# A change to a kernel

A Trainium2 kernel in Tile. Each change is traced through the code before it is run; then its result is given, and at the end why.

## The inputs

From the reference program:

~~~python
D_MODEL = 1024
BATCH = 1
SEQ = 256
DEPTH = 2
N_META = 16
BLOCK = 128
PAD_LEN = BLOCK - N_META
EPS = 1e-6
NEG_INF = -1e30
N_BRANCH = 4
D_BRANCH = 256
FOX_HEADS = 4
FOX_DH = 64
MLA_HEADS = 4
MLA_NOPE = 64
MLA_ROPE = 32
MLA_DV = 64
MLA_Q_RANK = 192
MLA_KV_RANK = 128
ROPE_BASE = 10000.0
GDN_HEADS = 4
GDN_DK = 64
GDN_DV = 64
GDN_CONV = 4
GDN_CHUNK = 64
LRU_WIDTH = 256
LRU_BLOCKS = 4
LRU_CONV = 4
LRU_C = 8.0
D_FF = 2816
OFF_FOX_QKV = 0
OFF_FOX_F = OFF_FOX_QKV + 3 * FOX_HEADS * FOX_DH
OFF_MLA_CQ = OFF_FOX_F + FOX_HEADS
OFF_MLA_CKV = OFF_MLA_CQ + MLA_Q_RANK
OFF_MLA_KR = OFF_MLA_CKV + MLA_KV_RANK
OFF_GDN_QKV = OFF_MLA_KR + MLA_ROPE
OFF_GDN_A = OFF_GDN_QKV + GDN_HEADS * (2 * GDN_DK + GDN_DV)
OFF_GDN_B = OFF_GDN_A + GDN_HEADS
OFF_GDN_G = OFF_GDN_B + GDN_HEADS
OFF_LRU = OFF_GDN_G + GDN_HEADS * GDN_DV
N_IN = OFF_LRU + LRU_WIDTH
kernel_name = "hybrid_fox_mla_gdn_rglru_macaron"
~~~

The reference program's inputs, by name, type and shape:

~~~text
x: float32 [1, 256, 1024]
meta: float32 [16, 1024]
ln_ffn1: float32 [2, 1024]
ffn1_wi: float32 [2, 1024, 5632]
ffn1_wo: float32 [2, 2816, 1024]
ln_mix: float32 [2, 1024]
w_in: float32 [2, 1024, 2412]
fox_bf: float32 [2, 4]
mla_gq: float32 [2, 192]
mla_wq: float32 [2, 192, 384]
mla_gkv: float32 [2, 128]
mla_wkv: float32 [2, 128, 512]
gdn_conv: float32 [2, 4, 768]
gdn_alog: float32 [2, 4]
gdn_dtb: float32 [2, 4]
gdn_gon: float32 [2, 64]
lru_conv: float32 [2, 4, 256]
lru_conv_b: float32 [2, 256]
lru_wa: float32 [2, 4, 64, 64]
lru_ba: float32 [2, 256]
lru_wx: float32 [2, 4, 64, 64]
lru_bx: float32 [2, 256]
lru_lam: float32 [2, 256]
w_gate: float32 [2, 4, 1024, 1024]
b_gate: float32 [2, 4, 1024]
w_branch: float32 [2, 4, 256, 1024]
w_out: float32 [2, 1024, 1024]
ln_ffn2: float32 [2, 1024]
ffn2_wi: float32 [2, 1024, 5632]
ffn2_wo: float32 [2, 2816, 1024]
ln_final: float32 [1024]
~~~

## The kernel

This version passes the check below. Parts that the changes do not touch are left out, as marked.

~~~python
from contextlib import ExitStack
import numpy as np
import concourse.bass as bass
import concourse.tile as tile
from concourse import mybir
F32 = mybir.dt.float32
F32R = mybir.dt.float32r
BF16 = mybir.dt.bfloat16
AF = mybir.ActivationFunctionType
ALU = mybir.AluOpType
AX = mybir.AxisListType
P = 128
D = 1024
# ... lines 14 to 17 left out
NM = 16
T = NM + SEQ
L = 2
EPS = 1e-6
NEG = -1e30
TOK = [(0, 16), (16, 128), (144, 128)]
# ... lines 24 to 57 left out
class Prog:
# ... lines 59 to 75 left out
        self.ev = {}
# ... lines 77 to 90 left out
        self.ps = pool("ps", space=bass.MemoryType.PSUM)
# ... lines 92 to 133 left out
    def take_wait(self, c, kind, shape=None, dt=F32, name="t"):
        while not self.free[kind]:
            yield
        r = self.take(kind, shape, dt, name)
        c.t = max(c.t, r.t)
        return r
    def give(self, r, t):
        self.free[r.tag[0]].append((t, r.tag[1]))
    def const(self, shape, dt=F32, name="c"):
        n = self.name(name)
        return self.cst.tile(shape, dt, tag=n, name=n)
# ... lines 145 to 154 left out
    def V(self, c, op_, **kw):
        getattr(self.nc.vector, op_)(**kw)
        out = kw["out"]
        n = max(self._n(out), self._n(kw["in_"]) if "in_" in kw else 0)
        per = 6.4 if op_ == "reciprocal" else 1.042
        c.t = self._go("dve", c.t, 72 + n * per)
# ... lines 161 to 166 left out
        per = 2.15 if op_ == "tensor_tensor" else 3.4
# ... lines 168 to 174 left out
    def A(self, c, out, in_, func, **kw):
        self.tab(func)
        self.nc.scalar.activation(out=out, in_=in_, func=func, **kw)
        ptr = sum(1 for k in ("bias", "scale") if k in kw and not isinstance(kw[k], float))
        c.t = self._go("act", c.t, 95 + 93 * ptr + self._n(out) / 1.2)
    def pe_go(self, c, one, k, load, lag, tile=(128, 128)):
        if c.t != c.pe_out:
            c.pe_in = c.t
        s = max(self.clk["pe"], c.pe_in)
        if tile != self.pe_tile:
            s += 95.0
            self.pe_tile = tile
        if tile != (128, 128):
            one += load
        else:
            s = max(s, self.pe_last + load)
            one = max(one, load) if k > 1 else one
        self.pe_last = s + (k - 1) * one
        self.clk["pe"] = s + k * one
        c.t = c.pe_out = s + k * one + lag
    def mm(self, c, out, lhsT, rhs, start=True, stop=True, lag=True):
        self.nc.tensor.matmul(out, lhsT, rhs, start=start, stop=stop)
        n = self._n(rhs)
        k = 2 if lhsT.dtype == F32 else 1
        one = n * 0.4427 + 5.0 if lhsT.dtype == F32R else n * k / 2.4 + 3.0
        up = lambda x: 32 if x <= 32 else 64 if x <= 64 else 128
        m = self._n(lhsT)
        tile = (128, 128) if lhsT.dtype == F32R else (up(lhsT.shape[0]), up(m))
        self.pe_go(c, one, k, m / 1.2 + 5.0, 90.0 if stop and lag else 0.0, tile)
    def tr(self, c, out, in_):
        k = in_.shape[0]
        self.nc.tensor.transpose(out, in_, self.ident[:k, :k])
        self.pe_go(c, k * 2 / 2.4 + 3.0, 1, self._n(in_) / 1.2 + 5.0, 90.0, (128 if k > 64 else 64 if k > 32 else 32, 128))
# ... lines 208 to 240 left out
        for _ in range(200):
# ... lines 242 to 259 left out
    def finish(self, *cs):
        k = 0
        t0 = self.clk["pe"]
# ... lines 263 to 286 left out
        self.chunks.append(dict(segs=segs, kt=kt, stride=stride, tiles=tiles))
# ... lines 288 to 299 left out
            p += c["tiles"]
# ... lines 301 to 304 left out
    def stage(self):
# ... lines 306 to 308 left out
        kt, st = c["kt"], c["stride"]
# ... lines 310 to 322 left out
    def pump(self):
        while self.np_ < len(self.pieces):
# ... lines 325 to 342 left out
            src = self.staged[ci]
# ... lines 344 to 399 left out
    def setup(self):
        nc, i = self.nc, self.i
        c = Chain("setup")
        self.ident = self.const([P, P], F32, "ident")
        self.ones = self.const([P, P], F32, "ones")
        nc.gpsimd.memset(self.ones, 1.0)
        nc.gpsimd.affine_select(out=self.ident, in_=self.ones, pattern=[[1, P]], compare_op=ALU.is_equal,
                                fill=0.0, base=0, channel_multiplier=-1)
        self.eps = self.const([P, 1], F32, "eps")
        nc.gpsimd.memset(self.eps, EPS)
        self.g1 = self.const([P, L * KD], F32, "g1")
        rows = self.take("S", [L * KD, P], name="g1r")
        nc.scalar.dma_start(out=rows.ap, in_=i["ln_ffn1"].rearrange("l (k p) -> (l k) p", p=P))
        ps = self.take("px", name="g1p")
        c.t = 3500.0
        self.tr(c, ps[:, :L * KD], rows.ap)
# ... lines 416 to 418 left out
    def POOL(self, c, op_, *a, **kw):
        getattr(self.nc.gpsimd, op_)(*a, **kw)
        c.t = self._go("pool", c.t, 1000.0 if op_ == "dma_start" else 400.0)
    def setup_rows(self, c):
# ... lines 423 to 426 left out
        self.POOL(c, "memset", rows, 0.0)
        self.prow = {}
        r = 0
        def put(key, ap2):
# ... lines 431 to 434 left out
            while done < n:
# ... lines 436 to 438 left out
                self.POOL(c, "dma_start", out=rows[p:p + m, b, :ap2.shape[1]], in_=ap2[done:done + m])
# ... lines 440 to 449 left out
        for l in range(L):
            for x in range(2):
                yield "pool"
                self.POOL(c, "dma_start", out=rows[r:r + 1, 0, 64 * x:64 * x + 64], in_=i["gdn_gon"][l:l + 1])
# ... lines 454 to 463 left out
        self.pv = self.const([P, 2 * P], F32, "pv")
        c.t += 3000
        for b in range(2):
            ps = yield from self.take_wait(c, "px", name="pvp")
            yield "pe"
            self.tr(c, ps[:, :P], rows[:, b, :])
# ... lines 470 to 478 left out
    def setup2(self, c):
        nc, i = self.nc, self.i
        yield from self.setup_rows(c)
        bd = self.const([P, P], F32, "bd")
        yield "pool"
        self.POOL(c, "memset", bd, 0.0)
        yield "pool"
        self.POOL(c, "memset", bd[0:64, 0:64], 1.0)
        yield "pool"
        self.POOL(c, "memset", bd[64:128, 64:128], 1.0)
        self.bd = bd
        mf = self.const([P, P], F32, "mf")
        self.identb = self.const([P, P], BF16, "identb")
# ... lines 492 to 498 stand in the diff
        self.POOL(c, "affine_select", out=mf, in_=mf, pattern=[[-1, P]], compare_op=ALU.is_ge,
                                fill=NEG, base=0, channel_multiplier=1)
        yield "dve"
        self.V(c, "tensor_copy", out=self.maskq, in_=mf)
        mg = mf
        yield "pool"
        self.POOL(c, "memset", mg, 0.0)
        yield "pool"
# ... lines 507 to 524 stand in the diff
        self.mH = self.const([P, 1], F32, "mH")
        for b in range(4):
            s = slice(32 * b, 32 * b + 32)
            yield "pool"
            self.POOL(c, "affine_select", out=self.mL[s], in_=self.ones[s, 0:1], pattern=[[0, 1]], compare_op=ALU.is_ge,
                                    fill=0.0, base=15, channel_multiplier=-1)
            yield "dve"
            self.V(c, "tensor_copy", out=e32[s, 0, :], in_=self.ident[s, s])
            yield "dve"
            self.V(c, "tensor_copy", out=e32[s, 1, :], in_=st[s, s])
        yield "dve"
        self.V(c, "tensor_scalar", out=self.mH, in0=self.mL, scalar1=-1.0, scalar2=1.0, op0=ALU.mult, op1=ALU.add)
        self.eye16 = self.const([P, 16], F32, "eye16")
        self.st16 = self.const([P, 16], F32, "st16")
        for x, dst in ((0, self.eye16), (1, self.st16)):
            yield "dve"
            self.V(c, "tensor_scalar", out=dst, in0=e32[:, x, 0:16], scalar1=self.mL, scalar2=None, op0=ALU.mult)
            yield "dve"
            self.V(c, "scalar_tensor_tensor", out=dst, in0=e32[:, x, 16:32], scalar=self.mH, in1=dst, op0=ALU.mult,
# ... lines 544 to 553 stand in the diff
            yield "pool"
            self.POOL(c, "dma_start", out=self.rot[32 * b:32 * b + 32], in_=i["rot"])
        fb = self.const([P, 2 * L], F32, "fb")
        yield "pool"
        self.POOL(c, "memset", fb[96:108], 0.0)
        yield "pool"
        self.POOL(c, "dma_start", out=fb[96:100, 0:L], in_=i["fox_bf"].rearrange("l h -> h l"))
        yield "pool"
        self.POOL(c, "dma_start", out=fb[100:104, 0:L], in_=i["gdn_dtb"].rearrange("l h -> h l"))
        yield "pool"
        self.POOL(c, "dma_start", out=fb[100:104, L:2 * L], in_=i["gdn_alog"].rearrange("l h -> h l"))
        sg = self.const([P, 1], F32, "sg")
        yield "pool"
        self.POOL(c, "affine_select", out=sg[96:108], in_=self.ones[96:108, 0:1], pattern=[[0, 1]], compare_op=ALU.is_ge,
                                fill=-1.0, base=-4, channel_multiplier=1)
        yield "pool"
        self.POOL(c, "affine_select", out=sg[96:108], in_=sg[96:108], pattern=[[0, 1]], compare_op=ALU.is_ge,
                                fill=-1.0, base=7, channel_multiplier=-1)
        self.sg = sg
        self.fsb = self.const([P, L], F32, "fsb")
# ... lines 574 to 576 left out
        self.fco = self.const([P, L], F32, "fco")
        yield AF.Exp
        self.A(c, self.fco[96:108], fb[96:108, L:2 * L], AF.Exp)
# ... lines 580 to 582 left out
        cb = self.const([P, 2], F32, "cb")
        yield "pool"
        self.POOL(c, "memset", cb[:, 0:1], -LN8)
        yield "pool"
        self.POOL(c, "memset", cb[:, 1:2], -LN2H)
# ... lines 588 to 590 left out
        w = self.const([P, 3 * n], F32, "lw")
        yield "act"
        self.A(c, w[:, 0:n], lam, AF.Abs)
        yield AF.Exp
        self.A(c, w[:, n:2 * n], w[:, 0:n], AF.Exp, scale=-1.0)
        yield AF.Ln
        self.A(c, w[:, 0:n], w[:, n:2 * n], AF.Ln, bias=1.0)
# ... lines 598 to 600 left out
        self.V(c, "tensor_tensor", out=w[:, 0:n], in0=w[:, 0:n], in1=w[:, n:2 * n], op=ALU.add)
        self.lc4 = self.const([P, n], F32, "lc4")
# ... lines 603 to 608 left out
        self.wq = self.const([P, 2, 384], F32, "wq")
        self.wkv = self.const([P, 4 * P], F32, "wkv")
        yield "pool"
        self.POOL(c, "memset", self.wq[64:128, 1, :], 0.0)
        self.lw = self.const([P, 4, P], F32, "lruw")
        yield "pool"
        self.POOL(c, "memset", self.lw, 0.0)
        yield from self.small(c, 0)
    def small(self, c, l):
        i = self.i
        jobs = []
        for x, rows in ((0, slice(0, 128)), (1, slice(128, 192))):
            src = i["mla_wq"][l, rows].rearrange("p (h c) -> p h c", h=4)
            n = rows.stop - rows.start
            hd = lambda ap: ap.rearrange("p (h c) -> p h c", h=4)
            jobs.append((hd(self.wq[0:n, x, 0:256]), src[:, :, 0:64]))
            jobs.append((hd(self.wq[0:n, x, 256:384]), src[:, :, 64:96]))
        src = i["mla_wkv"][l].rearrange("p (h c) -> p h c", h=4)
        for x in range(2):
            jobs.append((self.wkv[:, 256 * x:256 * x + 256].rearrange("p (h c) -> p h c", h=4),
                         src[:, :, 64 * x:64 * x + 64]))
        for a, nm in enumerate(("lru_wa", "lru_wx")):
            for b in range(4):
                p0 = 64 * (b % 2)
                jobs.append((self.lw[p0:p0 + 64, 2 * a + b // 2, p0:p0 + 64], i[nm][l, b]))
        for o, src in jobs:
            yield "pool"
            self.POOL(c, "dma_start", out=o, in_=src)
    def begin(self):
        nc, i = self.nc, self.i
        xn = [self.take("L", [P, D], name="xn") for _ in range(2)]
        mt = self.take("L", [NM, D], name="mt")
# ... lines 641 to 647 left out
        nc.sync.dma_start(out=mt.ap, in_=i["meta"])
        for q in range(4):
            sl = slice(q * 256, q * 256 + 256)
            for b in range(2):
                nc.sync.dma_start(out=xn[b][:, sl], in_=i["x"][0, b * P:(b + 1) * P, sl])
# ... lines 653 to 667 left out
        def columns(q):
            for k in (2 * q, 2 * q + 1):
                c = Chain("x", 4500.0 + 1500 * q)
                ps = self.take("pm" if q == 1 else "px", name="xT")
                ks = slice(k * P, (k + 1) * P)
# ... lines 673 to 676 left out
        def group(q):
# ... lines 678 to 685 left out
            sl = slice(512 * (q % 2), 512 * (q % 2) + 512)
            src = wf[:, 512 * q:512 * q + 512]
# ... lines 688 to 768 left out
        ps = yield from self.take_wait(c, "px", name="nrm")
# ... lines 770 to 789 left out
        for after, j, ps, c in self.late:
# ... lines 791 to 794 left out
        ps = {}
# ... lines 796 to 833 left out
    def ffn(self, l, d, n0, nxt, last):
# ... lines 835 to 837 left out
        def slot(x):
            while len(slots) <= x:
                if len(packs) < (5 if last else self.NL):
                    pk = self.take("L", [P, 4, n], F32R, "act")
# ... lines 842 to 847 left out
        for i in range(11):
# ... lines 849 to 859 left out
            def after_u(j, ps, c, gs=gs):
                s, gc = gs[j]
# ... lines 862 to 902 left out
    def last_out(self, d, X):
# ... lines 904 to 920 left out
        for hf in range(2):
            ps = [self.take("pm", name="fo") for _ in range(2)]
            sl = slice(hf * 512, hf * 512 + 512)
# ... lines 924 to 1000 left out
    def mixer(self, l, d, n0, nxt):
        self.l, self.n0 = l, n0
        self.ev = {}
# ... lines 1004 to 1028 left out
        for item in d["seq"]:
            if item[0] == "g":
                _, b, q = item
# ... lines 1032 to 1043 left out
            else:
                _, b, q, bi = item
# ... lines 1046 to 1105 left out
        ps = {}
# ... lines 1107 to 1120 left out
        for q, ks in ((0, range(4)), (1, range(4)), (0, range(4, 6)), (0, (6, 7)), (1, range(4, 8)), (2, range(8)),
                      (3, range(8))):
# ... lines 1123 to 1137 left out
    def p_evac(self, nm, ps, c, n0=0):
        R = self.R
        if nm[:2] in ("fq", "fk"):
            dst = self.qa if nm[1] == "q" else self.ka
# ... lines 1142 to 1162 left out
        self.ev[nm] = c.t
    def conv(self, c, src, key, base, step, bias=None):
# ... lines 1165 to 1178 left out
    def put_y(self, c, b, k, src, dst0, n):
        yh, yl, _ = self.y[b, k]
# ... lines 1181 to 1197 left out
    def lru(self, c, k):
# ... lines 1199 to 1203 left out
        for a, key in enumerate(("lba", "lbx")):
            ps = yield from self.take_wait(c, "px", name="lg")
# ... lines 1206 to 1256 left out
    def attend_tile(self, c, b, ti, qt, kt, vm, vl, dk):
# ... lines 1258 to 1265 left out
        qs = slice(q0, q0 + P)
# ... lines 1267 to 1282 left out
        else:
            pr = yield from self.take_wait(c, "L", [P, 4, 276], name="pr")
# ... lines 1285 to 1320 left out
        ps = yield from self.take_wait(c, "px", name="pl")
# ... lines 1322 to 1338 left out
        h4 = lambda ap: ap.rearrange("p (h d) -> p h d", h=4)
# ... lines 1340 to 1344 left out
        ps = yield from self.take_wait(c, "px", name="ot")
# ... lines 1346 to 1366 left out
        ps = yield from self.take_wait(c, "px", name="vt")
# ... lines 1368 to 1374 left out
        ps = yield from self.take_wait(c, "px", name="vt")
# ... lines 1376 to 1389 left out
    def mla(self, c):
        l = self.l
        nc = self.nc
        yield from self.wait_ev(c, "cq1", "misc")
        cq1, misc = self.p["cq1"], self.p["misc"]
# ... lines 1395 to 1403 left out
        ps = yield from self.take_wait(c, "px", name="nq")
# ... lines 1405 to 1424 left out
        def rope(c, x, dst):
            q = slice(64, 96) if x.shape[0] == 32 else slice(0, P)
# ... lines 1427 to 1433 left out
            self.V(c, "tensor_tensor", out=dst, in0=x, in1=self.rot[q, 0, :], op=ALU.mult)
            yield "dve"
            self.V(c, "tensor_tensor", out=dst, in0=w[q, :T], in1=dst, op=ALU.add)
            self.give(w, c.t)
        def q_up(c, x):
            ps = yield from self.take_wait(c, "px", name="qu")
            s = slice(x * P, (x + 1) * P)
            yield "pe"
            self.mm(c, ps[:, :T], self.wq[:, 0, s], cq1[:, :T], True, False)
            self.mm(c, ps[:, :T], self.wq[:, 1, s], misc[:, :T], False, True)
# ... lines 1444 to 1458 left out
        def k_rope(c):
            w = yield from self.take_wait(c, "S", name="kr")
            yield from rope(c, misc[64:96, :T], w[64:96, :T])
            yield "act"
            self.A(c, kt[64:96, :, :], w[64:96, None, :T].to_broadcast([32, 4, T]), AF.Copy)
            self.give(w, c.t)
            self.ev["kr_done"] = c.t
# ... lines 1466 to 1476 left out
        ps = yield from self.take_wait(c, "px", name="nk")
        yield "pe"
        self.mm(c, ps[:, :T], self.ones, sq[:, :T])
        yield AF.Ln
        self.A(c, sq[:, :T], ps[:, :T], AF.Ln, scale=1.0 / 128, bias=self.eps)
        yield AF.Exp
        self.A(c, sq[:, :T], sq[:, :T], AF.Exp, scale=-0.5)
# ... lines 1484 to 1491 left out
        def kv_up(c, x):
# ... lines 1493 to 1499 left out
            elif x == 2:
                for y in range(2):
                    self.mm(c, ps[:, y * 256:(y + 1) * 256], ckv[:, NM + y * P:NM + (y + 1) * P], self.wkv[:, 256:512])
                yield "act"
                self.A(c, vm.ap.rearrange("p x d -> p (x d)"), ps.ap, AF.Copy)
            else:
                self.mm(c, ps[:, 0:256], ckv[:, 0:P], self.wkv[:, 256:512])
                vl = yield from self.v_left(c, ps)
                left.append(vl)
# ... lines 1509 to 1511 left out
        self.spawn("y1a", self.attend, 1, qt, kt, vm, left[0], 96, l == 0, t=c.t)
    def fab(self, c):
        l = self.l
        nc = self.nc
        yield from self.wait_ev(c, "misc")
# ... lines 1517 to 1525 stand in the diff
        self.ev["misc_z"] = c.t
        yield "act"
        self.A(c, e[q, :T], zs[q, :T], AF.Abs)
        yield AF.Exp
        self.A(c, e[q, :T], e[q, :T], AF.Exp, scale=-1.0)
        yield AF.Ln
        self.A(c, e[q, :T], e[q, :T], AF.Ln, bias=1.0)
        yield "dve"
        self.V(c, "scalar_tensor_tensor", out=sp[q, :T], in0=zs[q, :T], scalar=0.0, in1=e[q, :T], op0=ALU.max,
               op1=ALU.add)
        yield "dve"
        self.V(c, "tensor_scalar", out=lg[q, :T], in0=sp[q, :T], scalar1=self.fco[q, l:l + 1], scalar2=None,
               op0=ALU.mult)
# ... lines 1539 to 1546 stand in the diff
        for h in range(4):
# ... lines 1548 to 1616 stand in the diff
        o = yield from self.conv(c, self.p[nm], "gconv", self.l * 24 + base, 6)
        yield AF.Silu
        self.A(c, o[:, :T], o[:, :T], AF.Silu)
        self.cvt[nm] = o
        if nm[1] == "v":
            self.ev["n_" + nm] = c.t
# ... lines 1623 to 1628 left out
        ps = yield from self.take_wait(c, "px", name="l2")
# ... lines 1630 to 1634 left out
        self.A(c, sq[:, :T], ps[:, :T], AF.Ln, bias=self.eps)
        self.give(ps, c.t)
        yield AF.Exp
        if nm[1] == "q":
            self.A(c, sq[:, :T], sq[:, :T], AF.Exp, scale=-0.5, bias=self.cb[:, 0:1])
        else:
            self.A(c, sq[:, :T], sq[:, :T], AF.Exp, scale=-0.5)
# ... lines 1642 to 1644 left out
        self.ev["n_" + nm] = c.t
    def g_gate(self, c, k):
# ... lines 1647 to 1650 left out
        self.ev[f"sg{k}"] = c.t
    def g_qk(self, c):
        yield from self.wait_ev(c, "dec", "n_gk0", "n_gk1", "n_gq0", "n_gq1")
        QT = yield from self.take_wait(c, "L", [P, 8, P], name="QT")
        self.QT = QT
        for ti in (1, 2, 0):
# ... lines 1657 to 1674 stand in the diff
    def drop_dec(self, c):
        if self.dec_uses == 2:
            self.give(self.dec, max(c.t, self.ev["QT"]))
    def g_nat(self, c):
        yield from self.wait_ev(c, "ns", "n_gk0", "n_gk1", "n_gv0", "n_gv1")
        h4 = lambda ap: ap.rearrange("p (h d) -> p h d", h=4)
        self.kd, self.r = [], []
        for ti in range(3):
            a, n = TOK[ti]
            ps = yield from self.take_wait(c, "px", name="nat")
            yield "pe"
            for k in range(2):
                self.tr(c, ps[:n, k * P:(k + 1) * P], self.cvt[f"gk{k}"][:, a:a + n])
                self.tr(c, ps[:n, 256 + k * P:256 + (k + 1) * P], self.cvt[f"gv{k}"][:, a:a + n])
            kd = yield from self.take_wait(c, "S", [P, 256], name="kd")
            r = yield from self.take_wait(c, "S", [P, 256], name="r")
            yield "dve"
            self.V(c, "tensor_tensor", out=h4(kd[:n]), in0=h4(ps[:n, 0:256]),
                   in1=self.nsv(3, ti, n)[:, :, None].to_broadcast([n, 4, 64]), op=ALU.mult)
# ... lines 1694 to 1696 left out
            self.kd.append(kd)
            self.r.append(r)
            self.ev[f"nat{ti}"] = c.t
        for k in range(2):
            self.give(self.cvt[f"gv{k}"], c.t)
    def gdn(self, c):
        l = self.l
        nc = self.nc
        self.cvt = {}
        self.dec_uses = 0
        self.ncv = 0
        self.mt = yield from self.take_wait(c, "S", [16, 12, 16], name="mt")
        subs = [self.spawn("gp" + nm, self.g_prep, nm, base) for nm, base in
# ... lines 1710 to 1712 left out
        mt = self.mt
        AT = yield from self.take_wait(c, "L", [P, 8, P], name="AT")
        bc = yield from self.take_wait(c, "S", [P, 16, 12], name="bc")
        Xc = yield from self.take_wait(c, "S", [P, 16, 12], name="Xc")
        nc.gpsimd.memset(bc[:, :, 8:12], 0.0)
        yield from self.wait_ev(c, "dec", "n_gk0", "n_gk1")
        dec = self.dec
        kn = [self.cvt["gk0"], self.cvt["gk1"]]
        yield "act"
# ... lines 1722 to 1742 stand in the diff
            s = slice(32 * b, 32 * b + 32)
            o = bc[s, :, 0:8].rearrange("p i h -> p h i")
            yield "dve"
            self.V(c, "tensor_scalar", out=o, in0=AT[s, :, 32 * b:32 * b + 16], scalar1=self.mL[s], scalar2=None,
                   op0=ALU.mult)
            yield "dve"
            self.V(c, "scalar_tensor_tensor", out=o, in0=AT[s, :, 32 * b + 16:32 * b + 32], scalar=self.mH[s], in1=o,
                   op0=ALU.mult, op1=ALU.add)
        yield "dve"
        self.V(c, "tensor_copy", out=bc[0:16, :, 8:12].rearrange("p i h -> p h i"), in_=mt[:, 0:4, :])
        yield "dve"
        self.V(c, "tensor_tensor", out=bc.ap, in0=bc.ap, in1=self.st16[:, :, None].to_broadcast([P, 16, 12]),
# ... lines 1755 to 1758 left out
        for k in range(15, 0, -1):
# ... lines 1760 to 1764 left out
            self.V(c, "tensor_tensor", out=tmp[:, k:, :], in0=tmp[:, k:, :],
                   in1=bc[:, k:k + 1, :].to_broadcast([P, m, 12]), op=ALU.mult)
            yield "dve"
            self.V(c, "tensor_tensor", out=Xc[:, k:, :], in0=Xc[:, k:, :], in1=tmp[:, k:, :], op=ALU.add)
        self.give(bc, c.t)
        self.give(tmp, c.t)
        Xh = yield from self.take_wait(c, "S", [P, 8, 32], name="Xh")
        Tc = yield from self.take_wait(c, "S", [P, 8, 32], name="Tc")
        XM = yield from self.take_wait(c, "S", [16, 4, 16], name="XM")
        P1 = yield from self.take_wait(c, "S", [P, 8, 32], name="P1")
        xp = Xc[:, :, 0:8].rearrange("p i h -> p h i")
        yield "dve"
        self.V(c, "tensor_scalar", out=Xh[:, :, 0:16], in0=xp, scalar1=self.mL, scalar2=None, op0=ALU.mult)
        yield "dve"
        self.V(c, "tensor_scalar", out=Xh[:, :, 16:32], in0=xp, scalar1=self.mH, scalar2=None, op0=ALU.mult)
        fl = lambda r: r.ap.rearrange("p a b -> p (a b)")
        yield "dve"
        nc.vector.transpose(out=fl(Tc), in_=fl(Xh))
        c.t = self._go("dve", c.t, 340)
        sl = [slice(32 * b, 32 * b + 32) for b in range(4)]
# ... lines 1785 to 1792 stand in the diff
        self.give(ps, c.t)
# ... lines 1794 to 1801 stand in the diff
               op0=ALU.mult, op1=ALU.add)
        self.give(ps, c.t)
        yield "dve"
        nc.vector.transpose(out=fl(Tc), in_=fl(Xh))
        c.t = self._go("dve", c.t, 340)
# ... lines 1807 to 1810 left out
        def side(c):
# ... lines 1812 to 1814 left out
            for s in sl[:2]:
                yield "act"
                self.A(c, T64[s, :, s], Tc[s, :, :], AF.Copy)
            for s in sl:
                yield "act"
                self.A(c, XF[s, :, s], Xh[s, :, :], AF.Copy)
        sd = self.spawn("gside", side, t=c.t)
# ... lines 1822 to 1829 stand in the diff
        yield "act"
        self.A(c, P1[96:128], v[96:128], AF.Copy)
        self.give(ps, c.t)
# ... lines 1833 to 1844 stand in the diff
        self.V(c, "tensor_copy", out=T64[32:64, :, 0:32], in_=v[32:64])
        yield "act"
        self.A(c, XF[64:96, :, 96:128], v[64:96], AF.Copy)
        yield "dve"
        self.V(c, "tensor_copy", out=XF[0:32, :, 32:64], in_=v[0:32])
        self.give(ps, c.t)
        for r in (Xh, Tc, P1):
            self.give(r, c.t)
        ps = yield from self.take_wait(c, "px", name="p2")
        v = ps.ap.rearrange("p (h j) -> p h j", h=8)
        yield "pe"
        for hc in range(8):
            self.mm(c, v[64:128, hc, :], AT[0:64, hc, 64:128], T64[0:64, hc, :])
# ... lines 1858 to 1864 left out
        ps = yield from self.take_wait(c, "px", name="x2")
        v = ps.ap.rearrange("p (h j) -> p h j", h=8)
        yield "pe"
        for hc in range(8):
            self.mm(c, v[0:64, hc, :], P2[64:128, hc, :], XF[64:128, hc, 64:128])
        yield "dve"
        self.V(c, "tensor_copy", out=XF[0:64, 0:4, 64:128], in_=v[0:64, 0:4])
        yield "act"
        self.A(c, XF[0:64, 4:8, 64:128], v[0:64, 4:8], AF.Copy)
        self.give(ps, c.t)
        self.give(P2, c.t)
        self.give(AT, c.t)
# ... lines 1877 to 1903 stand in the diff
                x = XF[:, (ti - 1) * 4 + h, :] if ti else XM[:, h, :]
                self.mm(c, ps[:n, h * 64:(h + 1) * 64], x, r[:n, h * 64:(h + 1) * 64])
            yield "dve"
            self.V(c, "tensor_tensor", out=h4(r[:n]), in0=h4(ps[:n, 0:256]),
                   in1=self.nsv(4, ti, n)[:, :, None].to_broadcast([n, 4, 64]), op=ALU.mult)
            self.give(ps, c.t)
# ... lines 1910 to 1929 stand in the diff
                    self.Sold = S
                S = S2
            self.give(kd, c.t)
        while any(not x.done for x in outs):
            yield
        c.t = max([c.t] + [x.t for x in outs])
        for s in list(self.cvt.values())[:4] + [S, self.Sold, XM, XF, self.QT, mt, self.ns] + self.r:
            self.give(s, c.t)
        for k in range(2):
            self.give(self.p[f"gg{k}"], c.t)
    def gdn_out(self, c, ti, vnew, S):
        a, n = TOK[ti]
        h4 = lambda ap: ap.rearrange("p (h d) -> p h d", h=4)
# ... lines 1943 to 1959 stand in the diff
            x = self.QT[:, (ti - 1) * 4 + h, :] if ti else self.mt[:, 4 + h, :]
            self.mm(c, ps[:n, h * 64:(h + 1) * 64], x, vnew[:n, h * 64:(h + 1) * 64])
        yield "dve"
        if ti:
            self.V(c, "tensor_tensor", out=oq[:n], in0=oq[:n], in1=ps[:n, 0:256], op=ALU.add)
        else:
            self.V(c, "tensor_copy", out=oq[:n], in_=ps[:n, 0:256])
# ... lines 1967 to 1969 left out
        self.A(c, sq[:n, 0:256], oq[:n], AF.Square)
        yield "dve"
        self.V(c, "tensor_reduce", out=sq[:n, 256:260], in_=h4(sq[:n, 0:256]), axis=AX.X, op=ALU.add)
        yield AF.Ln
        self.A(c, sq[:n, 260:264], sq[:n, 256:260], AF.Ln, scale=1.0 / 64, bias=self.eps[:n])
        yield AF.Exp
        self.A(c, sq[:n, 264:268], sq[:n, 260:264], AF.Exp, scale=-0.5)
        yield "dve"
        self.V(c, "tensor_tensor", out=h4(oq[:n]), in0=h4(oq[:n]),
               in1=sq[:n, 264:268, None].to_broadcast([n, 4, 64]), op=ALU.mult)
        self.give(sq, c.t)
        ps = yield from self.take_wait(c, "px", name="ot")
        yield "pe"
        for k in range(2):
            self.tr(c, ps[:, k * P:k * P + n], oq[:n, k * P:(k + 1) * P])
        self.give(oq, c.t)
# ... lines 1986 to 1997 left out
    def build(self, nl=L, stop=None):
        plans = []
        for l in range(nl):
            lastl = l == L - 1
            n0 = NM if lastl else 0
            plans.append((self.plan_ffn(l, "ffn1_wi", "ffn1_wo", False), self.plan_mix(l, n0),
# ... lines 2004 to 2007 left out
        for l in range(nl):
            lastl = l == L - 1
            n0 = NM if lastl else 0
# ... lines 2011 to 2048 left out
~~~

## The check

Each version is built for the chip and then run in the instruction-level simulator with its race detector on. The run must end, and the outputs must be finite and agree with the reference within bounds. A version can fail by a data race, a semaphore race, a deadlock, NaN or inf, wrong values, a read of memory that it has not written, or a refusal by the build. The simulator fills memory that was never written with NaN and refuses most reads of bytes that still belong to an earlier tile. Tile gives a tile its slot at its first write; tiles of one tag take their slots in the order in which the code first writes them, while other ready work may be reordered; a deadlock over slots is found when the kernel is built.

## Change 1, to the kernel above

~~~diff
--- before.py
+++ after.py
@@ -492,7 +492,7 @@
         yield "dve"
         self.V(c, "tensor_copy", out=self.identb, in_=self.ident)
         self.maskq = self.const([P, P], BF16, "maskq")
-        self.maskk = self.const([P, P], BF16, "maskk")
+        self.maskk = self.const([P, T], BF16, "maskk")
         yield "pool"
         self.POOL(c, "memset", mf, 0.0)
         yield "pool"
@@ -507,18 +507,20 @@
         self.POOL(c, "affine_select", out=mg, in_=mg, pattern=[[1, P]], compare_op=ALU.is_ge,
                                 fill=NEG, base=0, channel_multiplier=-1)
         yield "dve"
-        self.V(c, "tensor_copy", out=self.maskk, in_=mg)
+        self.V(c, "tensor_copy", out=self.maskk[:, 0:NM], in_=mg[:, 0:NM])
+        for b in range(2):
+            yield "dve"
+            self.V(c, "tensor_copy", out=self.maskk[:, NM + b * P:NM + (b + 1) * P], in_=mg)
         st = self.const([P, P], F32, "st")
         yield "pool"
         self.POOL(c, "affine_select", out=st, in_=self.ones, pattern=[[1, P]], compare_op=ALU.is_gt,
                                 fill=0.0, base=0, channel_multiplier=-1)
         misc = self.const([P, 768], F32, "sel")
-        q = slice(96, 108)
         sel = misc[:, 0:512].rearrange("p (h c) -> p h c", h=4)
         o4 = self.ones[:, 0:1].to_broadcast([P, 4 * P]).rearrange("p (h c) -> p h c", h=4)
         yield "pool"
-        self.POOL(c, "affine_select", out=sel[q], in_=o4[q], pattern=[[-1, 4], [0, P]], compare_op=ALU.is_equal,
-                                fill=0.0, base=-4, channel_multiplier=1)
+        self.POOL(c, "affine_select", out=sel, in_=o4, pattern=[[-1, 4], [0, P]], compare_op=ALU.is_equal,
+                                fill=0.0, base=-36, channel_multiplier=1)
         self.sel = sel
         e32 = self.const([P, 2, 32], F32, "e32")
         self.mL = self.const([P, 1], F32, "mL")
@@ -544,10 +546,10 @@
                    op1=ALU.add)
         sel2 = misc[:, 512:768].rearrange("p (a c) -> p a c", a=2)
         yield "pool"
-        self.POOL(c, "affine_select", out=misc[q, 512:768].rearrange("p (h c) -> p h c", h=4),
-                                in_=self.ones[:, 0:1].to_broadcast([P, 256]).rearrange("p (h c) -> p h c", h=4)[q],
+        self.POOL(c, "affine_select", out=misc[:, 512:768].rearrange("p (h c) -> p h c", h=4),
+                                in_=self.ones[:, 0:1].to_broadcast([P, 256]).rearrange("p (h c) -> p h c", h=4),
                                 pattern=[[-1, 4], [0, 64]], compare_op=ALU.is_equal,
-                                fill=0.0, base=-4, channel_multiplier=1)
+                                fill=0.0, base=-68, channel_multiplier=1)
         self.sel2 = sel2
         self.rot = self.const([P, 2, T], F32, "rot")
         for b in range(4):
@@ -1517,9 +1519,11 @@
         q = slice(96, 108)
         misc = self.p["misc"]
         st = []
-        for _ in range(6):
+        for _ in range(5):
             st.append((yield from self.take_wait(c, "S", name="fab")))
-        zs, e, sp, lg, gc, eh = st
+        zs, e, sp, lg, pk = st
+        nc.gpsimd.memset(pk[:, :T], 0.0)
+        g, u, w = slice(32, 44), slice(64, 76), slice(0, 12)
         yield "dve"
         self.V(c, "tensor_scalar", out=zs[q, :T], in0=misc[q, :T], scalar1=self.sg[q], scalar2=self.fsb[q, l:l + 1],
                op0=ALU.mult, op1=ALU.add)
@@ -1539,8 +1543,39 @@
         yield
         for a, n in TOK:
             yield "dve"
-            self.V(c, "tensor_tensor_scan", out=gc[q, a:a + n], data0=self.ones[q, 0:1].to_broadcast([12, n]), data1=lg[q, a:a + n],
-                   initial=0.0, op0=ALU.mult, op1=ALU.add)
+            self.V(c, "tensor_tensor_scan", out=pk[g, a:a + n], data0=self.ones[q, 0:1].to_broadcast([12, n]),
+                   data1=lg[q, a:a + n], initial=0.0, op0=ALU.mult, op1=ALU.add)
+        yield AF.Exp
+        self.A(c, pk[u, :T], pk[g, :T], AF.Exp)
+        yield AF.Exp
+        self.A(c, pk[w, :T], lg[q, :T], AF.Exp)
+        for a, n in TOK:
+            yield "dve"
+            self.V(c, "tensor_scalar", out=e[g, a:a + n], in0=pk[g, a:a + n], scalar1=pk[g, a + n - 1:a + n],
+                   scalar2=-1.0, op0=ALU.subtract, op1=ALU.mult)
+        yield AF.Exp
+        self.A(c, pk[q, :T], e[g, :T], AF.Exp)
+        ps = yield from self.take_wait(c, "px", name="ns")
+        yield "pe"
+        for ti, (a, n) in enumerate(TOK):
+            self.tr(c, ps[:n, ti * P:(ti + 1) * P], pk[:, a:a + n])
+        for pr in range(2):
+            self.mm(c, ps[:, 384 + 3 * pr:387 + 3 * pr], self.sel2[:, pr, :], pk[:, 15:T:128])
+        ns = yield from self.take_wait(c, "S", name="ns")
+        for t0, k, m in ((1, 2, P), (0, 1, 16)):
+            src = ps[:m, t0 * P:(t0 + k) * P].rearrange("p (x c) -> p x c", c=32)
+            dst = ns[:m, t0 * 64:(t0 + k) * 64].rearrange("p (x c) -> p x c", c=16)
+            yield "dve"
+            self.V(c, "tensor_copy", out=dst[:, :, 4:12], in_=src[:, :, 4:12])
+            for x, o in ((0, 8), (1, 4)):
+                yield "dve"
+                self.V(c, "tensor_scalar", out=dst[:, x::4, 0:4], in0=src[:, x::4, o:o + 4], scalar1=-1.0,
+                       scalar2=None, op0=ALU.mult)
+        yield "dve"
+        self.V(c, "tensor_copy", out=ns[:, 192:198], in_=ps[:, 384:390])
+        self.give(ps, c.t)
+        self.ns = ns
+        self.ev["ns"] = c.t
         yield "dve"
         self.V(c, "tensor_tensor_scan", out=zs[96:100, :T], data0=self.ones[96:100, 0:1].to_broadcast([4, T]), data1=sp[96:100, :T],
                initial=0.0, op0=ALU.mult, op1=ALU.add)
@@ -1548,69 +1583,23 @@
             nc.gpsimd.dma_start(out=self.ka[64:65, h, :], in_=zs[96 + h:97 + h, :T])
         self.ev["ncum"] = c.t + 5000
         yield
-        eg, be = e, lg
-        for a, n in TOK:
-            yield "dve"
-            self.V(c, "tensor_scalar", out=eh[q, a:a + n], in0=gc[q, a:a + n], scalar1=gc[q, a + n - 1:a + n],
-                   scalar2=-1.0, op0=ALU.subtract, op1=ALU.mult)
-        yield AF.Exp
-        self.A(c, eg[q, :T], gc[q, :T], AF.Exp)
-        yield AF.Exp
-        self.A(c, be[q, :T], lg[q, :T], AF.Exp)
-        yield AF.Exp
-        self.A(c, eh[q, :T], eh[q, :T], AF.Exp)
-        yield
-        ps = yield from self.take_wait(c, "px", name="ns")
-        for ti, (a, n) in enumerate(TOK):
-            for x, src in enumerate((be, gc, eg, eh)):
-                o = ti * 48 + x * 12
-                yield "pe"
-                nc.tensor.transpose(ps[:n, o:o + 12], src[q, a:a + n], self.ident[q, 96:108])
-                self.pe_go(c, 13.0, 1, 107.0, 90.0)
-        for pr in range(2):
-            yield "pe"
-            self.mm(c, ps[:, 160 + 3 * pr:163 + 3 * pr], self.sel2[q, pr, :],
-                    eg[q, 15:T:128])
-        yield
-        ns = yield from self.take_wait(c, "S", name="ns")
-        for ti, m in ((0, 16), (1, P), (2, P)):
-            yield "dve"
-            self.V(c, "tensor_copy", out=ns[:m, ti * 48:ti * 48 + 48], in_=ps[:m, ti * 48:ti * 48 + 48])
-        yield "dve"
-        self.V(c, "tensor_copy", out=ns[:, 160:166], in_=ps[:, 160:166])
-        self.give(ps, c.t)
-        for ti, m in ((0, 16), (1, P), (2, P)):
-            b = ti * 48
-            yield "dve"
-            self.V(c, "tensor_scalar", out=ns[:m, b:b + 4], in0=ns[:m, b + 8:b + 12], scalar1=-1.0, scalar2=None,
-                   op0=ALU.mult)
-            yield "dve"
-            self.V(c, "tensor_scalar", out=ns[:m, b + 12:b + 16], in0=ns[:m, b + 16:b + 20], scalar1=-1.0,
-                   scalar2=None, op0=ALU.mult)
-        self.ns = ns
-        self.ev["ns"] = c.t
-        yield
         dec = yield from self.take_wait(c, "L", [P, 4, T], name="dec")
         for h in range(4):
             ps = yield from self.take_wait(c, "px", name="dc")
             yield "pe"
-            self.mm(c, ps[:, :T], self.sel[q, h, :], gc[q, :T], True, False)
-            for ti, (a, n) in enumerate(TOK):
-                yield "pe"
-                self.mm(c, ps[:, a:a + n], self.identb, self.maskk[:, :n], False, ti == 2)
-            yield
+            self.mm(c, ps[:, :T], self.sel[:, h, :], pk[:, :T], True, False)
+            self.mm(c, ps[:, :T], self.identb, self.maskk, False, True)
             for ti, (a, n) in enumerate(TOK):
                 yield AF.Exp
                 self.A(c, dec[:n, h, a:a + n], ps[:n, a:a + n], AF.Exp,
-                       bias=ns[:n, ti * 48 + 12 + h:ti * 48 + 13 + h])
+                       bias=ns[:n, ti * 64 + 16 + h:ti * 64 + 17 + h])
             self.give(ps, c.t)
-            yield
-        for s in st:
-            self.give(s, c.t)
+        for x in st:
+            self.give(x, c.t)
         self.dec = dec
         self.ev["dec"] = c.t
     def nsv(self, x, ti, n, h0=0, hs=4, step=1):
-        b = ti * 48 + (0, 12, 28, 40, 8)[x]
+        b = ti * 64 + (0, 16, 36, 52, 8)[x]
         return self.ns[:n, b + h0:b + h0 + (hs - 1) * step + 1:step]
     def g_prep(self, c, nm, base):
         yield from self.wait_ev(c, nm)
@@ -1657,18 +1646,16 @@
             if ti == 0 and self.l == L - 1:
                 continue
             a, n = TOK[ti]
-            for e in range(2):
-                ps = yield from self.take_wait(c, "px", name="kq")
-                p0 = 64 * e
-                v = ps[:, 0:256].rearrange("p (x i) -> p x i", x=2)
-                yield "pe"
-                for x in range(2):
-                    self.mm(c, v[:n, x, :n], self.cvt[f"gk{x}"][p0:p0 + 64, a:a + n],
-                            self.cvt[f"gq{x}"][p0:p0 + 64, a:a + n])
-                qd = QT[:, (ti - 1) * 4 + e:(ti - 1) * 4 + e + 3:2, :] if ti else self.mt[:, 4 + e:4 + e + 3:2, :]
-                yield "dve"
-                self.V(c, "tensor_tensor", out=qd, in0=v[:n, :, :n], in1=self.dec[:n, e::2, a:a + n], op=ALU.mult)
-                self.give(ps, c.t)
+            ps = yield from self.take_wait(c, "px", name="kq")
+            v = ps.ap.rearrange("p (h i) -> p h i", h=4)
+            yield "pe"
+            for h in range(4):
+                s = slice(64 * (h % 2), 64 * (h % 2) + 64)
+                self.mm(c, v[:n, h, :n], self.cvt[f"gk{h // 2}"][s, a:a + n], self.cvt[f"gq{h // 2}"][s, a:a + n])
+            qd = QT[:, (ti - 1) * 4:ti * 4, :] if ti else self.mt[:, 4:8, :]
+            yield "dve"
+            self.V(c, "tensor_tensor", out=qd, in0=v[:n, :, :n], in1=self.dec[:n, :, a:a + n], op=ALU.mult)
+            self.give(ps, c.t)
         self.ev["QT"] = c.t
         self.dec_uses += 1
         self.drop_dec(c)
@@ -1722,21 +1709,18 @@
         self.A(c, Xc.ap, self.eye16[:, :, None].to_broadcast([P, 16, 12]), AF.Copy)
         for ti in (1, 2, 0):
             a, n = TOK[ti]
-            for e in range(2):
-                ps = yield from self.take_wait(c, "px", name="kk")
-                p0 = 64 * e
-                v = ps[:, 0:256].rearrange("p (x i) -> p x i", x=2)
-                yield "pe"
-                for x in range(2):
-                    kk = kn[x][p0:p0 + 64, a:a + n]
-                    self.mm(c, v[:n, x, :n], kk, kk)
-                for x in range(2):
-                    h = e + 2 * x
-                    yield "dve"
-                    self.V(c, "scalar_tensor_tensor", out=AT[:, (ti - 1) * 4 + h, :] if ti else mt[:, h, :],
-                           in0=v[:n, x, :n], scalar=self.nsv(0, ti, n, h, 1),
-                           in1=dec[:n, h, a:a + n], op0=ALU.mult, op1=ALU.mult)
-                self.give(ps, c.t)
+            ps = yield from self.take_wait(c, "px", name="kk")
+            v = ps.ap.rearrange("p (h i) -> p h i", h=4)
+            yield "pe"
+            for h in range(4):
+                kk = kn[h // 2][64 * (h % 2):64 * (h % 2) + 64, a:a + n]
+                self.mm(c, v[:n, h, :n], kk, kk)
+            for h in range(4):
+                yield "dve"
+                self.V(c, "scalar_tensor_tensor", out=AT[:, (ti - 1) * 4 + h, :] if ti else mt[:, h, :],
+                       in0=v[:n, h, :n], scalar=self.nsv(0, ti, n, h, 1),
+                       in1=dec[:n, h, a:a + n], op0=ALU.mult, op1=ALU.mult)
+            self.give(ps, c.t)
         self.dec_uses += 1
         self.drop_dec(c)
         for b in range(4):
@@ -1785,8 +1769,8 @@
         ps = yield from self.take_wait(c, "px", name="p0")
         v = ps[:, 0:256].rearrange("p (h j) -> p h j", h=8)
         yield "pe"
-        for s in sl:
-            for hc in range(8):
+        for hc in range(8):
+            for s in sl:
                 self.mm(c, v[s, hc, :], AT[s, hc, s], Tc[s, hc, :])
         yield "act"
         self.A(c, P1.ap, v, AF.Copy)
@@ -1794,8 +1778,8 @@
         ps = yield from self.take_wait(c, "px", name="x0")
         v = ps[:, 0:256].rearrange("p (h j) -> p h j", h=8)
         yield "pe"
-        for s in sl:
-            for hc in range(8):
+        for hc in range(8):
+            for s in sl:
                 self.mm(c, v[s, hc, :], P1[s, hc, :], Xh[s, hc, :])
         yield "dve"
         self.V(c, "scalar_tensor_tensor", out=Xh[:, :, 16:32], in0=v[:, :, 16:32], scalar=self.mL, in1=Xh[:, :, 16:32],
@@ -1822,8 +1806,8 @@
         ps = yield from self.take_wait(c, "px", name="p1")
         v = ps[:, 0:256].rearrange("p (h j) -> p h j", h=8)
         yield "pe"
-        for b in (0, 2):
-            for hc in range(8):
+        for hc in range(8):
+            for b in (0, 2):
                 self.mm(c, v[sl[b + 1], hc, :], AT[sl[b], hc, sl[b + 1]], Tc[sl[b], hc, :])
         yield "dve"
         self.V(c, "tensor_copy", out=P1[32:64], in_=v[32:64])
@@ -1833,12 +1817,9 @@
         ps = yield from self.take_wait(c, "px", name="x1")
         v = ps[:, 0:256].rearrange("p (h j) -> p h j", h=8)
         yield "pe"
-        for b in (0, 2):
-            s, t_ = sl[b], sl[b + 1]
-            for hc in range(8):
-                self.mm(c, v[s, hc, :], P1[t_, hc, :], Xh[t_, hc, :])
-                if b == 0:
-                    self.mm(c, v[t_, hc, :], Xh[t_, hc, :], P1[t_, hc, :])
+        for hc in range(8):
+            for o, t_, x, y in ((sl[0], sl[1], P1, Xh), (sl[2], sl[3], P1, Xh), (sl[1], sl[1], Xh, P1)):
+                self.mm(c, v[o, hc, :], x[t_, hc, :], y[t_, hc, :])
         while not sd.done:
             yield
         yield "dve"
@@ -1877,27 +1858,28 @@
         h4 = lambda ap: ap.rearrange("p (h d) -> p h d", h=4)
         S = None
         outs = []
+        states = []
+        for _ in range(2):
+            x = yield from self.take_wait(c, "S", [P, 2, P], name="S")
+            nc.gpsimd.memset(x.ap, 0.0)
+            states.append(x)
         for ti in range(3):
             a, n = TOK[ti]
             yield from self.wait_ev(c, f"nat{ti}")
             r, kd = self.r[ti], self.kd[ti]
             if ti:
-                for e in range(2):
-                    ps = yield from self.take_wait(c, "px", name="ks")
-                    p0 = 64 * e
-                    v = ps[:, :P].rearrange("p (x d) -> p x d", x=2)
-                    yield "pe"
-                    for x in range(2):
-                        self.mm(c, v[:n, x, :], kn[x][p0:p0 + 64, a:a + n], S[p0:p0 + 64, x, :])
-                    tk = yield from self.take_wait(c, "S", [P, 2, 64], name="tk")
-                    yield "dve"
-                    self.V(c, "tensor_tensor", out=tk[:n], in0=v[:n],
-                           in1=self.nsv(2, ti, n, e, 2, 2)[:, :, None].to_broadcast([n, 2, 64]), op=ALU.mult)
-                    self.give(ps, c.t)
-                    yield "dve"
-                    self.V(c, "tensor_tensor", out=h4(r[:n])[:, e::2, :], in0=h4(r[:n])[:, e::2, :], in1=tk[:n],
-                           op=ALU.subtract)
-                    self.give(tk, c.t)
+                ps = yield from self.take_wait(c, "px", name="ks")
+                yield "pe"
+                for x in range(2):
+                    self.mm(c, ps[:n, x * P:(x + 1) * P], kn[x][:, a:a + n], S[:, x, :])
+                tk = yield from self.take_wait(c, "S", [P, 256], name="tk")
+                yield "dve"
+                self.V(c, "tensor_tensor", out=h4(tk[:n]), in0=h4(ps[:n, 0:256]),
+                       in1=self.nsv(2, ti, n)[:, :, None].to_broadcast([n, 4, 64]), op=ALU.mult)
+                self.give(ps, c.t)
+                yield "dve"
+                self.V(c, "tensor_tensor", out=r[:n], in0=r[:n], in1=tk[:n], op=ALU.subtract)
+                self.give(tk, c.t)
             ps = yield from self.take_wait(c, "px", name="vn")
             yield "pe"
             for h in range(4):
@@ -1910,20 +1892,22 @@
             if ti > 0 or l < L - 1:
                 outs.append(self.spawn("y2o", self.gdn_out, ti, r, S, t=c.t))
             if ti < 2:
-                S2 = yield from self.take_wait(c, "S", [P, 2, 64], name="S")
+                S2 = states[ti]
                 ps = yield from self.take_wait(c, "px", name="su")
                 yield "pe"
-                for h in range(4):
-                    p0 = 64 * (h % 2)
-                    self.mm(c, ps[p0:p0 + 64, (h // 2) * 64:(h // 2) * 64 + 64], kd[:n, h * 64:(h + 1) * 64],
-                            r[:n, h * 64:(h + 1) * 64])
                 for x in range(2):
-                    yield "dve"
+                    self.mm(c, ps[:, x * P:(x + 1) * P], kd[:n, x * P:(x + 1) * P], r[:n, x * P:(x + 1) * P])
+                v = ps[:, 0:256].rearrange("p (x d) -> p x d", x=2)
+                for e in range(2):
+                    s = slice(64 * e, 64 * e + 64)
                     if ti == 0:
-                        self.V(c, "tensor_copy", out=S2[:, x, :], in_=ps[:, x * 64:(x + 1) * 64])
-                    else:
-                        self.V(c, "scalar_tensor_tensor", out=S2[:, x, :], in0=S[:, x, :],
-                               scalar=self.ns[:, 160 + 3 * x + ti:161 + 3 * x + ti], in1=ps[:, x * 64:(x + 1) * 64],
+                        yield "dve"
+                        self.V(c, "tensor_copy", out=S2[s, :, s], in_=v[s, :, s])
+                        continue
+                    for x in range(2):
+                        yield "dve"
+                        self.V(c, "scalar_tensor_tensor", out=S2[s, x, s], in0=S[s, x, s],
+                               scalar=self.ns[s, 192 + 3 * x + ti:193 + 3 * x + ti], in1=v[s, x, s],
                                op0=ALU.mult, op1=ALU.add)
                 self.give(ps, c.t)
                 if S is not None:
@@ -1943,17 +1927,14 @@
         yield from self.wait_ev(c, "QT")
         oq = yield from self.take_wait(c, "S", [P, 256], name="oq")
         if ti:
-            for e in range(2):
-                ps = yield from self.take_wait(c, "px", name="qs")
-                p0 = 64 * e
-                v = ps[:, :P].rearrange("p (x d) -> p x d", x=2)
-                yield "pe"
-                for x in range(2):
-                    self.mm(c, v[:n, x, :], self.cvt[f"gq{x}"][p0:p0 + 64, a:a + n], S[p0:p0 + 64, x, :])
-                yield "dve"
-                self.V(c, "tensor_tensor", out=h4(oq[:n])[:, e::2, :], in0=v[:n],
-                       in1=self.nsv(2, ti, n, e, 2, 2)[:, :, None].to_broadcast([n, 2, 64]), op=ALU.mult)
-                self.give(ps, c.t)
+            ps = yield from self.take_wait(c, "px", name="qs")
+            yield "pe"
+            for x in range(2):
+                self.mm(c, ps[:n, x * P:(x + 1) * P], self.cvt[f"gq{x}"][:, a:a + n], S[:, x, :])
+            yield "dve"
+            self.V(c, "tensor_tensor", out=h4(oq[:n]), in0=h4(ps[:n, 0:256]),
+                   in1=self.nsv(2, ti, n)[:, :, None].to_broadcast([n, 4, 64]), op=ALU.mult)
+            self.give(ps, c.t)
         ps = yield from self.take_wait(c, "px", name="o")
         yield "pe"
         for h in range(4):
~~~

### Trace

**Step 1. The hunks in order.**
- a. `maskk` grows to [128, 272] bf16, filled by three copies.
- b. `sel` and `sel2` are built on all 128 partitions, bases -36 and -68.
- c. `fab`: five "S" tiles; new `pk`, memset, slices g=32:44, u=64:76, w=0:12, q=96:108.
- d. Scan writes `pk[g]`; three Exps fill `pk`; three full transposes and two `sel2` matmuls into one "px" tile; `ns` stride becomes 64.
- e. `dc`: one mask matmul over 272 columns; new bias and `nsv` offsets.
- f. `kq` and `kk`: four heads in one "px" tile instead of two tiles.
- g. `p0`, `x0`, `p1`, `x1`: loop orders swapped.
- h. State becomes two zeroed [128, 2, 128] tiles; `ks`, `su`, `qs` become K=128 or M=128 matmuls.

**Step 2. Constants.** `maskk` columns 0:16, 16:144, 144:272 are all written, matching TOK. `sel` is 1 where p - h - 36 = 0, so partitions 36 to 39, rows 4 to 7 of g. The old base -4 on slice 96:108 picked rows 4 to 7 too. `sel2` is 1 at p = 68 + h, rows 4 to 7 of u, which holds exp(gc), the old `eg`. Both selections agree.

**Step 3. Who writes `pk`?** `nc.gpsimd.memset(pk[:, :T], 0.0)` covers all partitions before the K=128 reads, so the zero selector rows meet zeros or finite values. The remaining rows:
- `pk[0:12]` = exp(lg), the old `be`.
- `pk[32:44]` = gc.
- `pk[64:76]` = exp(gc).
- `pk[96:108]` = exp of `e[g]`, the old `eh`.

`e[g]` is written for all three TOK ranges before its Exp; the earlier use of `e` was on q only. Every operand starts at partition 0, 32, 64 or 96. The scan's `data0` and `data1` both start at 96, and the `tensor_scalar` input and pointer both start at 32, so no instruction has inputs in two quadrants.

**Step 4. The `ns` bank.** Transposes write columns 0:128 (16 partitions), 128:256 and 256:384. The `sel2` matmuls write 384:387 and 387:390; `pk[:, 15:T:128]` gives columns 15, 143, 271. All five use 128 rows, one row tile, and none accumulates. For (t0,k,m) = (1,2,128), `src` is [128, 8, 32] and `dst` is `ns[:, 64:192]` as [128, 8, 16]. Group 0 negates columns 8:12 into 0:4, giving -beta at b+0. Group 1 negates 4:8, giving -gc at b+16. The `nsv` offsets are 36 = 32+4 (eg), 52 = 48+4 (eh) and 8 (beta). All lie in written ranges, and (0,1,16) covers the rows that ti=0 reads with n=16. `ns[:, 192:198]` is read at 192+3x+1, that is 193 and 196. The indices hold.

**Step 5. `dc`.** `sel[:, h, :]` against `pk[:, :T]` opens the group over 272 columns on four quadrants; the mask matmul adds onto the same columns. 272 fp32 is 1088 bytes, inside a bank. The bias column is ti*64+16+h, which is -gc of head h.

**Step 6. `kk`: do two row tiles now share a bank?** The removed loop took a fresh tile per `e`, with `p0 = 64 * e`, so each tile saw one row tile. The new code takes one `ps`, viewed [128, 4, 128]: 512 fp32, exactly one 2 KiB bank. First trip, ti=1, a=16, n=128:
- h=0: `kn[0][0:64]`, rows 0:64, out columns 0:128, partitions 0:128.
- h=1: `kn[0][64:128]`, rows 64:128, out columns 128:256, partitions 0:128.
- h=2: rows 0:64, columns 256:384.
- h=3: rows 64:128, columns 384:512.

Consecutive matmuls alternate row tiles and write the same four quadrants of one bank. The Trainium skill, "PSUM — Partial Sum Buffer", states that two TensorE writes from different row tiles of one tiling mode into one bank and quadrant collide, with an error at four or more fp32 columns, and that software must synchronise them. The Trainium skill, "TensorE: Matmul & The Clock Gate", states that matmuls start and end in order, but that distinct row groups run concurrently, a few nanoseconds apart. Order therefore does not separate h=0 from h=1.

Does any wait lie between them? They read finished `cvt` tiles and write disjoint columns, under one `yield "pe"`. Tile gives two TensorE instructions queue order only. The per-`e` tile that kept them apart went with the removed block. Trip ti=2 repeats the pattern; ti=0 does so on quadrant 0 with 16 columns. The conflict stands on every schedule.

**Step 7. `kq`.** `s = slice(64 * (h % 2), ...)` alternates rows 0:64 and 64:128 into `v[:n, h, :n]` of a single bank, the same pattern as step 6. Both blocks wait on "dec", so either may come first. The arithmetic is sound: head h is half h%2 of tile h//2, equal to the old h = e + 2x.

**Step 8. `p0`, `x0`, `p1`.** Row tiles now alternate on each matmul. In `p0` and `x0`, row tile s writes `v[s, hc, :]`, so each row tile owns its quadrant. In `p1`, rows 0:32 write quadrant 1 and rows 64:96 write quadrant 3. The collision unit is bank by quadrant, and no quadrant gets two row tiles.

**Step 9. `x1`.** Per hc: rows 32:64 to quadrant 0, rows 96:128 to quadrant 2, rows 32:64 to quadrant 1. The three quadrants read afterwards, `v[32:64]`, `v[64:96]` and `v[0:32]`, are each written by one row tile for hc 0 to 7.

**Step 10. State.** The memset zeroes both tiles, and only `S2[s, ., s]` is written, so each stays block diagonal. `kn[x][:, a:a+n]` against `S[:, x, :]` gives head 2x+e at columns x*128+64e, which is h*64. `su` yields cross-head blocks that are never read. All of these start at row 0. `states[0]` and `states[1]` return as `Sold` and `S`. They are now held from before the loop, which is earlier than before; the size of the "S" pool is left out.

**Step 11. Weighing.** Indices, first writes and operand partitions close in steps 2 to 5 and 8 to 10. A shortage of "S" slots is not shown by the printed lines. The fault of steps 6 and 7 is fixed in the instruction stream: unsynchronised writes from rows 0:64 and 64:128 into one bank and the same quadrants, first at ti=1 of layer 0. Values would match in a sequential run, so the expected failure is a PSUM bank conflict reported as a data race. A refusal at build or a detector that overlooks it are the lesser possibilities.

Verdict before the run: it fails with a data race (chance of passing: 14 in 100).

### Result

The version failed with a data race.

~~~text
PsumBankConflict: PSUM bank conflict (core 0): PE WRITE(kq_475_3394) and the earlier PE WRITE(kq_475_3394) both use PSUM bank 7, partitions 0-31, and nothing orders them: the earlier instruction is PE instruction #2095 and engine PE is only synchronized with PE instructions through #2066. PSUM collision: two Tensor Engine matmuls from different row tiles (stationary operands at SBUF partitions 0 and 64, tiling mode 64x128) write the same PSUM bank quadrant (partitions 0-127 and 0-127) without ordering. The PE array runs different row tiles of one tiling mode concurrently; on trn2 this is NRT error 1004 (PSUM_COLLISION) at 4 or more fp32 columns per matmul and silently wrong sums at 1-2 columns.
Prior Instruction I-3395 :  PE Matmult wait:S[DVE_49]>=290 out=[dt.float32@kq_475_3394_set:[[512, 128], [1, 128]]] in=[dt.float32@cv_414_3006_set+16:[[276, 64], [1, 128]], dt.float32@cv_399_2903_set+16:[[276, 64], [1, 128]]] start_tensor_calc=True stop_tensor_calc=True tile_size=(64, 128) tile_position=(0, 0) 
Current Instruction I-3396 :  PE Matmult out=[dt.float32@kq_475_3394_set+128:[[512, 128], [1, 128]]] in=[dt.float32@cv_414_3006_set+17680:[[276, 64], [1, 128]], dt.float32@cv_399_2903_set+17680:[[276, 64], [1, 128]]] start_tensor_calc=True stop_tensor_calc=True tile_size=(64, 128) tile_position=(64, 0) 
~~~

## Trying a fix

Step 7 found this fault. I-3395 (SBUF partition 0, columns from 0) and I-3396 (partition 64, offset 128) are `kq` at h=0 and h=1, both in PSUM bank 7. Step 6 names its twin, `kk`. Each half `e` needs its own `ps`.

~~~diff
--- before.py
+++ after.py
@@ -1647,14 +1647,15 @@
                 continue
             a, n = TOK[ti]
-            ps = yield from self.take_wait(c, "px", name="kq")
-            v = ps.ap.rearrange("p (h i) -> p h i", h=4)
-            yield "pe"
-            for h in range(4):
-                s = slice(64 * (h % 2), 64 * (h % 2) + 64)
-                self.mm(c, v[:n, h, :n], self.cvt[f"gk{h // 2}"][s, a:a + n], self.cvt[f"gq{h // 2}"][s, a:a + n])
-            qd = QT[:, (ti - 1) * 4:ti * 4, :] if ti else self.mt[:, 4:8, :]
-            yield "dve"
-            self.V(c, "tensor_tensor", out=qd, in0=v[:n, :, :n], in1=self.dec[:n, :, a:a + n], op=ALU.mult)
-            self.give(ps, c.t)
+            for e in range(2):
+                ps = yield from self.take_wait(c, "px", name="kq")
+                s = slice(64 * e, 64 * e + 64)
+                v = ps[:, 0:256].rearrange("p (x i) -> p x i", x=2)
+                yield "pe"
+                for x in range(2):
+                    self.mm(c, v[:n, x, :n], self.cvt[f"gk{x}"][s, a:a + n], self.cvt[f"gq{x}"][s, a:a + n])
+                qd = QT[:, (ti - 1) * 4 + e:(ti - 1) * 4 + e + 3:2, :] if ti else self.mt[:, 4 + e:4 + e + 3:2, :]
+                yield "dve"
+                self.V(c, "tensor_tensor", out=qd, in0=v[:n, :, :n], in1=self.dec[:n, e::2, a:a + n], op=ALU.mult)
+                self.give(ps, c.t)
         self.ev["QT"] = c.t
         self.dec_uses += 1
@@ -1710,16 +1711,18 @@
         for ti in (1, 2, 0):
             a, n = TOK[ti]
-            ps = yield from self.take_wait(c, "px", name="kk")
-            v = ps.ap.rearrange("p (h i) -> p h i", h=4)
-            yield "pe"
-            for h in range(4):
-                kk = kn[h // 2][64 * (h % 2):64 * (h % 2) + 64, a:a + n]
-                self.mm(c, v[:n, h, :n], kk, kk)
-            for h in range(4):
-                yield "dve"
-                self.V(c, "scalar_tensor_tensor", out=AT[:, (ti - 1) * 4 + h, :] if ti else mt[:, h, :],
-                       in0=v[:n, h, :n], scalar=self.nsv(0, ti, n, h, 1),
-                       in1=dec[:n, h, a:a + n], op0=ALU.mult, op1=ALU.mult)
-            self.give(ps, c.t)
+            for e in range(2):
+                ps = yield from self.take_wait(c, "px", name="kk")
+                v = ps[:, 0:256].rearrange("p (x i) -> p x i", x=2)
+                yield "pe"
+                for x in range(2):
+                    kk = kn[x][64 * e:64 * e + 64, a:a + n]
+                    self.mm(c, v[:n, x, :n], kk, kk)
+                for x in range(2):
+                    h = e + 2 * x
+                    yield "dve"
+                    self.V(c, "scalar_tensor_tensor", out=AT[:, (ti - 1) * 4 + h, :] if ti else mt[:, h, :],
+                           in0=v[:n, x, :n], scalar=self.nsv(0, ti, n, h, 1),
+                           in1=dec[:n, h, a:a + n], op0=ALU.mult, op1=ALU.mult)
+                self.give(ps, c.t)
         self.dec_uses += 1
         self.drop_dec(c)
~~~

Each `kq` or `kk` tile now receives one row tile, and a reused slot waits for the vector reads of its last use. Heads e and e+2 keep their destinations. One "px" slot is held at a time, so the patch adds no slot demand. The packed selectors, block-diagonal states and swapped loops stay. The main remaining risk is a fault beyond the stop; the printed operands otherwise fit, so passing is likelier. Chance of passing: 77 in 100.

The patched version passed the check.

The run confirms that a separate `ps` for each `e` cures the conflict in `kq` (not run on a chip). The `kk` hunk was not tested alone, since the failing run stopped at `kq`. The patch gives up hunk f: each trip again takes two "px" tiles, and `g_qk` again makes two multiplies into `QT` or `mt`. The packed `pk`, the block-diagonal states and the swapped loops stay. No further place to mend shows in the printed lines.

## Why change 1 failed

The rule that decides the case is in the message, and the Trainium skill, "PSUM — Partial Sum Buffer", agrees: two TensorE writes from different row tiles of one tiling mode into one bank and quadrant must be ordered by software. The earlier kernel was protected by taking a fresh `ps` for each `e`.

The fault counts on a chip too: the page gives error 1004 at four or more fp32 columns, and these matmuls write 128 at ti=1 (not run on a chip).

The trace in hindsight. Step 6 decided it by running `kk` head by head and finding rows 0:64 and 64:128 in one bank and quadrant. Step 7 carried that to `kq`, the pair the message names.

The result settles the order left open in step 7: `kq` is met first. It also settles step 11's doubts: the build accepted the kernel and the detector caught the pair.

Step 10 left open the size of the "S" pool; the patched version keeps those lines and passes, so the slots suffice. Steps 8 and 9, on separate quadrants, are confirmed for the simulator only.

To carry over. When a change merges several PSUM tiles into one bank, list each matmul's operand start partition and output quadrants. Matmuls from different row tiles of one tiling mode that write the same bank and quadrant need separate tiles, or a wait or an explicit drain between them, even when their columns are disjoint.
